# A change to a kernel

A Trainium2 kernel in raw Bass. Each change is traced through the code before it is run; then its result is given, and at the end why.

## The inputs

From the reference program:

~~~python
D_MODEL = 1024
BATCH = 1
SEQ = 128
DEPTH = 2
DEC_BATCH = 1
DEC_SEQ = 512
PAST_LEN = 128
GRID_W = 64
ML_HEADS = 4
ML_HEAD_DIM = 128
ML_WIDTH = ML_HEADS * ML_HEAD_DIM
ML_CHUNK = 64
CV_WIDTH = 512
CV_TAPS = 3
NA_HEADS = 8
NA_HEAD_DIM = 64
NA_WIDTH = NA_HEADS * NA_HEAD_DIM
NA_WIN_ROWS = 8
NA_WIN_COLS = 16
NA_QBLOCK = 16
NA_KBAND = 32
N_BRANCH = 3
N_EXPERTS = 16
EC_CAPACITY_FACTOR = 2
MOE_FF = 1024
ROPE_BASE = 10000.0
NORM_EPS = 1e-6
PROJ_SIZES = (ML_WIDTH, ML_WIDTH, ML_WIDTH, ML_WIDTH, 2 * ML_HEADS, 2 * ML_HEADS,
              CV_WIDTH, CV_WIDTH, CV_WIDTH, NA_WIDTH, NA_WIDTH, NA_WIDTH, N_BRANCH * D_MODEL)
PROJ_WIDTH = sum(PROJ_SIZES)
kernel_name = 'hybrid_mlstm_conv_natten_ec_diffusion_step'
~~~

The reference program's inputs, by name, type and shape:

~~~text
x_prompt: float32 [1, 128, 1024]
x_sample: float32 [1, 512, 1024]
c: float32 [1, 1024]
cache_ctx_k: float32 [1, 2, 128, 8, 64]
cache_ctx_v: float32 [1, 2, 128, 8, 64]
state_mlstm_c: float32 [1, 2, 2, 4, 128, 128]
state_mlstm_n: float32 [1, 2, 2, 4, 128]
state_mlstm_m: float32 [1, 2, 2, 4]
c_ctx: float32 [1024]
ada_w: float32 [2, 1024, 6144]
ada_b: float32 [2, 6144]
norm1_g: float32 [2, 1024]
norm2_g: float32 [2, 1024]
w_in: float32 [2, 1024, 8208]
b_in: float32 [2, 8208]
ml_fbias: float32 [2, 2, 4]
ml_out_g: float32 [2, 512]
cv_w: float32 [2, 3, 512]
na_q_g: float32 [2, 64]
na_k_g: float32 [2, 64]
na_rpb: float32 [2, 8, 15, 31]
w_pa: float32 [2, 512, 1024]
w_pb: float32 [2, 512, 1024]
w_pc: float32 [2, 512, 1024]
w_o: float32 [2, 1024, 1024]
w_router: float32 [2, 1024, 16]
w_gate: float32 [2, 16, 1024, 1024]
w_up: float32 [2, 16, 1024, 1024]
w_down: float32 [2, 16, 1024, 1024]
~~~

## The kernel

This version passes the check below. Parts that the changes do not touch are left out, as marked.

~~~python
import concourse.bass as bass
from concourse import mybir
# ... lines 3 to 8 stand in the diff
P = 128
D = 1024
KD = D // P
DEPTH = 2
TP, TS = 128, 512
T = TP + TS
HALF = T // 2
NTILE = T // P
# ... lines 17 to 20 left out
WB = 512
KB = WB // P
NBLK, QB, KBAND = 4, 16, 32
NE, FF = 16, 1024
CAP_P, CAP_S = 2 * TP // NE, 2 * TS // NE
CAP = CAP_S + CAP_P
NPAIR = NE // 2
# ... lines 28 to 33 left out
C_CB, C_CC, C_CH = 2064, 2576, 3088
C_NQ, C_NK, C_NV, C_GT = 3600, 4112, 4624, 5136
PROJ = C_GT + 3 * D
# ... lines 37 to 39 left out
NPRM = Q_BV + 2 * WB
B_MQ, B_MK, B_MO, B_CB, B_CC, B_CH, B_NQ, B_NK, B_GT = 0, 4, 12, 16, 20, 24, 28, 32, 40
K_ID, K_ONE, K_BLK, K_ROT, K_COS, K_SIN = 0, 128, 256, 384, 512, 1024
# ... lines 43 to 55 stand in the diff
class Signal:
    def __init__(self, sem, per_layer, unit=1):
        self.sem, self.per_layer, self.unit = sem, per_layer, unit
    def at(self, l, k):
        return self.sem, (l * self.per_layer + k) * self.unit
# ... lines 61 to 73 stand in the diff
        par = sb("par", [P, NPRM])
        rowpar = sb("rowpar", [8, 4])
        silu_c = sb("silu_c", [P, KD, 2])
        mod = sb("mod", [P, 48, 2])
        a1 = sb("a1", [P, KD, 2])
        a2 = sb("a2", [P, KD, 2])
        eps = sb("eps", [P, 1])
        acol = sb("acol", [P, 2, NTILE, 8])
        wr = sb("wr", [P, KD, NE])
        wg16 = sb("wg16", [P, KD, 16])
        gq = sb("gq", [P, 1])
        rbias = sb("rbias", [8, 1])
        wend = sb("wend", [P, 8])
# ... lines 87 to 99 stand in the diff
            return a.rearrange("p (%s) -> p %s" % (" ".join(names), " ".join(names)),
                               **{c: s for c, s in zip(names, shape)})
        ident = cst[:, K_ID:K_ID + P]
        ones = cst[:, K_ONE:K_ONE + P]
        blkones = cst[:, K_BLK:K_BLK + P]
        rotate = cst[:, K_ROT:K_ROT + P]
        cosT = cst[:, K_COS:K_COS + TS]
        sinT = cst[:, K_SIN:K_SIN + TS]
# ... lines 108 to 113 stand in the diff
        y_cv = view(Y_TOP - 2 * KB * T, KB, T)
        mq = view(0, HM, T)
        mk = view(2560, HM, T)
        mv = view(5120, NTILE, WB)
# ... lines 118 to 141 left out
        cks = view(NA_C, KB, P)
# ... lines 143 to 145 left out
        assert NA_C + 2560 <= Y_TOP - KB * T
        cc_t = view(5120, KB, T)
        u_pad = view(7680, T + 4)
        conv_t = view(8324, T)
# ... lines 150 to 181 stand in the diff
        x_sq = signal("x_sq", 2 * KD)
        x_ss = signal("x_ss", 2)
        x_root = signal("x_root", 2)
# ... lines 185 to 247 left out
        pick_ready = signal("pick_ready", NPAIR)
        gated_ready = signal("gated_ready", NPAIR)
        scat_ps = signal("scat_ps", NPAIR)
        scat_ready = signal("scat_ready", NPAIR)
        gather_ps = signal("gather_ps", 3 * NPAIR)
        xg_ready = signal("xg_ready", 3 * NPAIR)
        up_ps = signal("up_ps", 2 * NE)
        silu_ready = signal("silu_ready", 2 * NE)
# ... lines 256 to 261 stand in the diff
        pe_passed = semaphore("pe_passed")
        dve_passed = semaphore("dve_passed")
        pool_passed = semaphore("pool_passed")
# ... lines 265 to 278 left out
        U_CV = unit("cv", 3 * KB)
        U_MG = unit("mg", 2 * 3 * KD)
        U_WO = unit("dve", KD)
# ... lines 282 to 290 left out
        def bank(u):
            return 2 * (u % 4)
# ... lines 293 to 301 left out
        SEG = [(0, TP), (TP, T)]
        steps = [(g, hd, d) for g in range(2) for hd in range(HM) for d in range(2)]
        e_before = [0]
        for g, _, _ in steps:
            e_before.append(e_before[-1] + (4 if g else 1))
        def stiles(g, d):
            if g == 0:
                return [(0, 0, P)]
            if d == 0:
# ... lines 311 to 316 stand in the diff
            def load(l, q, src, i=None, j=None):
                s = (q if i is None else j) % NSLOT
                before = l * SLOT_LAYER[s] + slot_uses(q)
                if i is not None:
                    before = before + i * (PAIR_CHUNKS // NSLOT)
                sp.wait_ge(slot_used[s], before + 1)
# ... lines 323 to 350 stand in the diff
            pool.dma_start(cst[:, :], const).then_inc(start_in, 16)
            pool.dma_start(silu_c[:, :, :], cond.rearrange("(k p) c -> p k c", p=P)).then_inc(start_in, 16)
            with pool.Fori(0, DEPTH) as l:
# ... lines 354 to 361 left out
                pool.sem_inc(pool_passed, 1)
                pool.dma_start(new_m[l, 0:HM, :], rowM[0:HM, 0, TP - 1:TP]).then_inc(state_out.sem, 16)
                pool.dma_start(new_m[l, HM:8, :], rowM[HM:8, 1, 0:1]).then_inc(state_out.sem, 16)
                pool.wait_ge(*state_copied.at(l, 8))
                pool.sem_inc(pool_passed, 1)
                pool.dma_start(new_cn[l, :, :, :].rearrange("g d v -> d g v"), cout).then_inc(state_out.sem, 16)
                pool.wait_ge(*h_done.at(l, 16))
                pool.sem_inc(pool_passed, 1)
                pool.dma_start(cks[:, :, :], ckT[l, :, :].rearrange("(j p) t -> p j t", p=P)).then_inc(ctx_in.sem, 16)
                pool.dma_start(cvs, cv[l, :, :]).then_inc(ctx_in.sem, 16)
                for t in range(NTILE):
                    pool.wait_ge(*nv_staged.at(l, t + 1))
                    pool.sem_inc(pool_passed, 1)
                    if t == 0:
                        pool.wait_ge(*head_normed.at(l, 12))
                        pool.sem_inc(pool_passed, 1)
# ... lines 378 to 386 left out
                pool.sem_inc(pool_passed, 1)
# ... lines 388 to 400 left out
                for s in range(8):
# ... lines 402 to 408 left out
                    if 1 <= s <= 6:
                        pool.wait_ge(*score_max.at(l, s + 2))
                        pool.sem_inc(pool_passed, 1)
                        bias_load(s + 1)
                    if s in (3, 5):
                        pool.wait_ge(*att_ps.at(l, (s - 1) // 2 + 1))
                        pool.sem_inc(pool_passed, 1)
# ... lines 416 to 424 left out
        def _(pe):
            def chunk(l, q, n, i=None, j=None):
                s = (q if i is None else j) % NSLOT
                before = l * SLOT_LAYER[s] + slot_uses(q)
                if i is not None:
                    before = before + i * (PAIR_CHUNKS // NSLOT)
                pe.wait_ge(slot_landed[s], (before + 1) * 16)
                return s, ring[:, s, :].rearrange("p (k n) -> p k n", n=n)
# ... lines 433 to 435 left out
            def tile_unit(l, u, weights, acts, nk):
                free_unit(l, u)
                for half in range(2):
                    for k in range(nk):
                        last = pe.matmul(ps[:, bank(u) + half, 0:HALF], weights(k),
# ... lines 441 to 464 stand in the diff
                    pe.wait_ge(*emptied(l, u0 - HM + i))
                    pe.matmul(ps[:, bank(u0 + i), :], rotate, src[:, i, TP:T], start=True, stop=True)\
                        .then_inc(unit_full.sem, 1)
            def head_sums(l, u0, n0, lhs, tmp):
                for i in range(KB):
# ... lines 470 to 483 stand in the diff
                    for half in range(2):
                        last = pe.matmul(ps[:, 2 + half, 0:HALF], ones, h[:, k, half * HALF:(half + 1) * HALF],
                                         start=(k == 0), stop=(k == KD - 1))
                last.then_inc(x_ss.sem, 1)
            def mlstm(l):
                def scores(s):
# ... lines 490 to 493 left out
                    lo, hi = SEG[g]
# ... lines 495 to 498 left out
                def broadcasts(s):
                    g, hd, d = steps[s]
                    lo, hi = SEG[g]
# ... lines 502 to 508 left out
                def sums(s):
                    g, hd, d = steps[s]
                    lo, hi = SEG[g]
# ... lines 512 to 552 left out
            def attention(l):
# ... lines 554 to 572 left out
                def outputs(s):
# ... lines 574 to 576 left out
                    def turn(a):
                        r = 4 * s + a
                        pe.wait_ge(*prob_ready.at(l, r + 1))
                        if r >= 2:
                            pe.wait_ge(*probT_ready.at(l, r - 1))
                        for i in range(nt):
                            last = pe.transpose(ps[:, 4 + r % 2, i * P:(i + 1) * P],
                                                prob[:, s % 2, a, i * P:(i + 1) * P], ident)
                        last.then_inc(probT_ps.sem, 1)
# ... lines 586 to 606 left out
                    for a in range(4):
                        if a < 3:
                            turn(a + 1)
# ... lines 610 to 612 left out
                for s in range(10):
                    if s == 2:
                        pe.wait_ge(*ctx_in.at(l, 2))
                    scores(s)
                    if s:
# ... lines 618 to 631 stand in the diff
                        pe.wait_ge(*yml_ready.at(l, KB))
                    if b == 1:
# ... lines 634 to 655 stand in the diff
                for t in range(NTILE):
                    for k in range(KD):
                        last = pe.matmul(ps[:, 0, t * NE:(t + 1) * NE], h[:, k, t * P:(t + 1) * P], wr[:, k, :],
                                         start=(k == 0), stop=(k == KD - 1))
                last.then_inc(logit_ps.sem, 1)
                for n in range(2 * NTILE):
# ... lines 662 to 673 left out
                pe.sem_inc(pe_passed, 1)
# ... lines 675 to 678 left out
            def experts(l, i):
                n = l * NPAIR + i
                pe.wait_ge(pick_ready.sem, n + 1)
                for dt in range(KD):
                    out = ps[:, dt // 3, (dt % 3) * 2 * CAP:(dt % 3 + 1) * 2 * CAP]\
                        .rearrange("p (e c) -> p e c", e=2)
                    for t in range(1, NTILE):
                        last = pe.matmul(out[:, :, 0:CAP_S], h_tok[:, t, dt * P:(dt + 1) * P],
                                         pick_s[:, t - 1, :, :], start=(t == 1), stop=(t == NTILE - 1))
                    last = pe.matmul(out[:, :, CAP_S:CAP], h_tok[:, 0, dt * P:(dt + 1) * P],
                                     pick_p[:, :, 0:CAP_P], start=True, stop=True)
# ... lines 690 to 692 left out
                for t in range(NTILE - 1):
                    pe.transpose(ps[:, 7, t * P:(t + 1) * P],
# ... lines 695 to 733 stand in the diff
                    q = 7 if dt % 2 == 0 else 5
                    if dt >= 2:
                        pe.wait_ge(x_added.sem, KD * n + dt - 1)
                    pe.matmul(ps[:, b, :], y_s[:, dt * P:(dt + 1) * P], scat_s, start=True, stop=True)
                    pe.matmul(ps[:, q, 0:TP], y_p[0:64, dt * P:(dt + 1) * P], scat_p[0:64, :],
                              start=True, stop=True).then_inc(spread_ps.sem, 1)
# ... lines 740 to 750 stand in the diff
                rope_rows(l, U_RQ, mq, 0)
                project(l, R_MK, U_MK)
                rope_rows(l, U_RK, mk, HM)
                project_tokens(l, R_MV, U_MV)
# ... lines 755 to 765 left out
                pe.sem_inc(pe_passed, 1)
# ... lines 767 to 782 left out
                pe.wait_ge(*emptied(l, U_NV + NTILE - 1))
# ... lines 784 to 794 left out
                pe.sem_inc(pe_passed, 1)
# ... lines 796 to 798 left out
        def _(act):
# ... lines 800 to 831 left out
            def head_roots(l, u0, tmp, scale):
                for i in range(KB):
                    empty(l, u0 + i, tmp[:, i, :], eps[:, :], ACT.Sqrt, scale)
                    act.drain()
                    act.sem_inc(root_ready.sem, 1)
            def mlstm(l):
                for s, (g, hd, d) in enumerate(steps):
# ... lines 839 to 848 left out
                    lo, hi = SEG[g]
# ... lines 850 to 893 left out
            act.wait_ge(start_in, 48)
            act.activation(silu_c[:, :, :], silu_c[:, :, :], ACT.Silu).then_inc(cond_ready, 1)
# ... lines 896 to 901 stand in the diff
                    empty(l, U_MQ + i, mq[:, i, :], bcol(B_MQ + i))
                for i in range(HM):
# ... lines 904 to 919 left out
                for u0, us, b0, dst in ((U_NQ, U_SQ, B_NQ, nq), (U_NK, U_SK, B_NK, nk)):
# ... lines 921 to 926 left out
                    if dst is nk:
                        act.wait_ge(*head_normed.at(l, HM + KB))
# ... lines 929 to 942 left out
                act.activation(aff[:, :, :], aff[:, :, :], ACT.Exp).then_inc(logit_exp.sem, 1)
                for n in range(2 * NTILE):
                    t, half = n // 2, n % 2
                    act.wait_ge(*tok_ps.at(l, n + 1))
                    act.activation(h_tok[:, t, half * 512:(half + 1) * 512], ps[:, 4 + n % 4, :], ACT.Copy)\
                        .then_inc(tok_copied.sem, 1)
                with act.Fori(0, NPAIR) as i:
                    n = l * NPAIR + i
# ... lines 951 to 964 stand in the diff
                                           ps[0:CAP_S, half, :], ACT.Copy)
                            act.activation(y_p[32 * e:32 * e + CAP_P, half * 512:(half + 1) * 512],
                                           ps[CAP_S:CAP, half, :], ACT.Copy).then_inc(down_copied.sem, 1)
                act.wait_ge(*layer_x.at(l, 1))
        @block.vector
        def _(dve):
            def root_x(l, r):
# ... lines 972 to 974 left out
                for k in range(KD):
                    dve.tensor_tensor(h[:, k, :], x[:, k, :], rstd[:, :], ALU.mult).then_inc(x_normed.sem, 1)
            def rope(l, u0, dst):
                for i in range(HM):
                    dve.wait_ge(*unit_full.at(l, u0 + i + 1))
                    dve.tensor_tensor(rope_tmp, ps[:, bank(u0 + i), :], sinT, ALU.mult).then_inc(dve_emptied.sem, 1)
                    dve.tensor_tensor(dst[:, i, TP:T], dst[:, i, TP:T], cosT, ALU.mult)
                    dve.drain()
                    dve.tensor_tensor(dst[:, i, TP:T], dst[:, i, TP:T], rope_tmp, ALU.add).then_inc(roped.sem, 1)
# ... lines 984 to 1015 left out
            def mlstm(l):
                def weights(s):
                    g, hd, d = steps[s]
                    lo, hi = SEG[g]
# ... lines 1020 to 1043 left out
                def divide(s):
                    g, hd, d = steps[s]
                    lo, hi = SEG[g]
# ... lines 1047 to 1056 left out
                    if d == 0:
                        dve.tensor_tensor(y_ml[:, hd, lo:hi], ps[:, 6, 0:n], e, ALU.mult).then_inc(h_done.sem, 1)
# ... lines 1059 to 1087 left out
            def attention(l):
                def maxima(s):
# ... lines 1090 to 1095 left out
                    for a in range(4):
                        dve.wait_ge(*score_ps.at(l, 4 * s + a + 1))
                        dve.sem_inc(dve_passed, 1)
# ... lines 1099 to 1104 left out
                def scale(s):
# ... lines 1106 to 1109 left out
                    for a in range(4):
                        dve.tensor_scalar(prob[:, s % 2, a, 0:w], prob[:, s % 2, a, 0:w], rs[:, s % 2, a:a + 1],
                                          None, ALU.mult).then_inc(prob_ready.sem, 1)
                def copy_out(nb):
                    dve.wait_ge(*att_ps.at(l, nb + 1))
                    src = ps[:, 6 + nb % 2, :].rearrange("p (j q) -> p j q", j=KB)
                    if nb == 0:
                        dve.tensor_copy(y_na[:, :, 0:TP], src).then_inc(att_copied.sem, 1)
# ... lines 1118 to 1130 left out
            def convolution(l):
# ... lines 1132 to 1135 left out
                for i in range(KB):
                    dve.wait_ge(*emptied(l, U_CV + 3 * i))
                    u = U_CV + 3 * i + 1
                    dve.wait_ge(*unit_full.at(l, u + 1))
                    dve.scalar_tensor_tensor(cols(conv_t), pair_ps(u), par[:, Q_BIN + B_CH + i:Q_BIN + B_CH + i + 1],
                                             cols(cc_t[:, i, :]), ALU.add, ALU.mult).then_inc(dve_emptied.sem, 1)
# ... lines 1142 to 1157 left out
                    dve.scalar_tensor_tensor(cols(y_cv[:, i, :]), pair_ps(u),
                                             par[:, Q_BIN + B_CB + i:Q_BIN + B_CB + i + 1], cols(conv_t),
                                             ALU.add, ALU.mult).then_inc(dve_emptied.sem, 1)
                    dve.drain()
                    dve.sem_inc(conv_done.sem, 1)
            def merge(l):
                for i in range(3 * KD):
                    dt = i % KD
                    dve.wait_ge(*emptied(l, U_MG + 2 * i))
                    dve.wait_ge(*unit_full.at(l, U_MG + 2 * i + 2))
# ... lines 1168 to 1174 left out
                    dve.sem_inc(merged_ready.sem, 1)
            def mix_in(l):
# ... lines 1177 to 1187 left out
                dve.sem_inc(x_mixed.sem, KD)
            def route(l):
# ... lines 1190 to 1200 left out
                dve.tensor_tensor(aff[:, :, :], aff[:, :, :], smax[:, :, None].to_broadcast([P, NTILE, NE]),
                                  ALU.mult).then_inc(aff_ready.sem, 1)
# ... lines 1203 to 1222 left out
                dve.tensor_scalar(pos_r[0:NE, :], pos_r[0:NE, :], -1.0, None, ALU.add).then_inc(pos_ready.sem, 1)
# ... lines 1224 to 1228 left out
            def experts(l, i):
# ... lines 1230 to 1234 left out
                pos_p = posT[:, 0, bass.ds(2 * i, 2)][:, :, None].to_broadcast(con)
                aff_p = aff[:, 0, bass.ds(2 * i, 2)][:, :, None].to_broadcast(con)
                dve.tensor_tensor(pick_s[:, :, :, :], iota[:, None, None, :].to_broadcast(lat), pos_s, ALU.is_equal)
                dve.tensor_tensor(pick_p[:, :, :], iota[:, None, 0:32].to_broadcast(con), pos_p, ALU.is_equal)\
                    .then_inc(pick_ready.sem, 1)
                dve.drain()
                dve.tensor_tensor(gated_s[:, :, :, :], pick_s[:, :, :, :], aff_s, ALU.mult)
                dve.tensor_tensor(gated_p[:, :, :], pick_p[:, :, :], aff_p, ALU.mult).then_inc(gated_ready.sem, 1)
# ... lines 1243 to 1256 stand in the diff
                    q = 7 if dt % 2 == 0 else 5
                    dve.scalar_tensor_tensor(x[:, dt, TP:T], ps[:, b, :], mod[:, 40 + dt, 1:2], x[:, dt, TP:T],
                                             ALU.mult, ALU.add)
                    dve.scalar_tensor_tensor(x[:, dt, 0:TP], ps[:, q, 0:TP], mod[:, 40 + dt, 0:1], x[:, dt, 0:TP],
                                             ALU.mult, ALU.add).then_inc(x_added.sem, 1)
# ... lines 1262 to 1264 left out
            with dve.Fori(0, DEPTH) as l:
                dve.wait_ge(*params_in.at(l, 5))
                dve.wait_ge(*mod_ps.at(l, 1))
# ... lines 1268 to 1271 left out
                for a, c, g in ((a1, 8, Q_G1), (a2, 32, Q_G2)):
                    dve.scalar_tensor_tensor(a[:, :, :], mod[:, c:c + 8, :], 1.0,
                                             par[:, g:g + 8][:, :, None].to_broadcast([P, 8, 2]),
                                             ALU.add, ALU.mult).then_inc(scale_ready.sem, 1)
# ... lines 1276 to 1290 left out
                for t in range(NTILE):
# ... lines 1292 to 1296 left out
                    dve.sem_inc(nv_staged.sem, 1)
# ... lines 1298 to 1300 left out
                dve.sem_inc(bias_zeroed.sem, 1)
# ... lines 1302 to 1309 left out
                dve.sem_inc(layer_x.sem, 1)
# ... lines 1311 to 1316 left out
    half = 32
# ... lines 1318 to 1382 left out
        aps.append(nc.dram_tensor(n, v.shape, mybir.dt.from_np(v.dtype), kind="ExternalInput").ap())
# ... lines 1384 to 1396 left out
~~~

## The check

Each version is built for the chip and then run in the instruction-level simulator with its race detector on. The run must end, and the outputs must be finite and agree with the reference within bounds. A version can fail by a data race, a semaphore race, a deadlock, NaN or inf, wrong values, a read of memory that it has not written, or a refusal by the build. The simulator fills memory that was never written with NaN and refuses most reads of bytes that still belong to an earlier tile. The race detector takes semaphore waits and drains, with what follows from them, as order. Queue order serves between TensorE's matmuls and transposes, except in the row-tile case below; on another engine it does not order a compute instruction's write after an earlier compute instruction's read, whatever the distance. It also counts as data races, when nothing orders them, two engines on one PSUM bank and 32-partition quadrant, reads included; two matmuls from different row tiles of one tiling mode into one bank and quadrant; and two Pool instructions in which different Q7 cores both read or both write the same 16 partitions, the cores being counted from each operand's start partition. A wait on an engine's compute instruction covers its earlier compute instructions. Most reads of SBUF or PSUM bytes last written under another tensor's name are refused, padding included.

## Change 1, to the kernel above

~~~diff
--- before.py
+++ after.py
@@ -3,6 +3,7 @@
 from contextlib import ExitStack
 import numpy as np
 F32 = mybir.dt.float32
+F32R = mybir.dt.float32r
 ALU = mybir.AluOpType
 ACT = mybir.ActivationFunctionType
 AX = mybir.AxisListType
@@ -43,13 +44,17 @@
 K_TRI, K_MASK, K_IOTA = 1536, 1792, 1920
 NCONST = 1984
 NSLOT = 4
-ADA_CHUNKS = 6 * D // 512
-(R_MQ, R_MK, R_MV, R_MO, R_NQ, R_NK, R_NV, R_CC, R_CH, R_CB) = range(ADA_CHUNKS, ADA_CHUNKS + 10)
-R_MERGE = R_CB + 1
-R_O = R_MERGE + 9
-R_END = R_O + 2
+CHUNK = 2048
+CC = CHUNK // KD
+ADA_CHUNKS = 6 * D // CC
+(R_MQ, R_MK, R_MV, R_MO, R_NQ, R_NK, R_NV) = range(ADA_CHUNKS, ADA_CHUNKS + 14, 2)
+R_CONV = R_NV + 2
+R_MERGE = R_CONV + 6
+R_O = R_MERGE + 18
+R_END = R_O + 4
 R_EXP = -(-R_END // NSLOT) * NSLOT
-PAIR_CHUNKS = 12
+EXP_CHUNKS = 12
+PAIR_CHUNKS = 2 * EXP_CHUNKS
 def slot_uses(q):
     return sum(1 for c in range(q % NSLOT, q, NSLOT) if c < R_END or c >= R_EXP)
 SLOT_LAYER = [slot_uses(R_EXP + NPAIR * PAIR_CHUNKS + s) for s in range(NSLOT)]
@@ -61,13 +66,15 @@
 def step_program(nc, xT, cond, const, prm, rowp, biasT, ckT, cv, c0, ada_w, w_in, w_pa, w_pb, w_pc,
                  w_o, w_router, w_gate, w_up, w_down, yT, new_k, new_v, new_cn, new_m, nv_dram):
     with ExitStack() as ctx:
-        def sb(name, shape):
-            return ctx.enter_context(nc.sbuf_tensor(name, shape, F32))
+        def sb(name, shape, dtype=F32):
+            return ctx.enter_context(nc.sbuf_tensor(name, shape, dtype))
         def signal(name, per_layer, unit=1):
             return Signal(ctx.enter_context(nc.semaphore(name)), per_layer, unit)
         def semaphore(name):
             return ctx.enter_context(nc.semaphore(name))
-        ring = sb("ring", [P, NSLOT, 4096])
+        ring = sb("ring", [P, NSLOT, CHUNK])
+        w_hi = sb("w_hi", [P, 2, CHUNK], F32R)
+        w_lo = sb("w_lo", [P, 2, CHUNK], F32R)
         x = sb("x", [P, KD, T])
         h = sb("h", [P, KD, T])
         cst = sb("cst", [P, NCONST])
@@ -87,13 +94,21 @@
         mx = sb("mx", [P, 2, 4])
         rs = sb("rs", [P, 2, 4])
         rstd = sb("rstd", [P, T])
-        ARENA = 21760
-        arena = sb("arena", [P, ARENA])
+        ARENA, FF_WORDS = 21760, 13312
+        arena_space = ExitStack()
+        arena = arena_space.enter_context(nc.sbuf_tensor("arena", [P, ARENA], F32))
+        arena_space.close()
+        arena_ff = sb("arena_ff", [P, FF_WORDS])
+        xg_hi = sb("xg_hi", [P, KD, 2, CAP], F32R)
+        xg_lo = sb("xg_lo", [P, KD, 2, CAP], F32R)
+        act_hi = sb("act_hi", [P, 2, KD, CAP], F32R)
+        act_lo = sb("act_lo", [P, 2, KD, CAP], F32R)
+        ctx.enter_context(nc.sbuf_tensor("arena_rest", [P, ARENA - FF_WORDS - 4 * 2 * KD * CAP], F32))
         ps = ctx.enter_context(nc.psum_tensor("ps", [P, 8, 512], F32))
-        def view(at, *shape):
+        def view(at, *shape, store=arena, size=ARENA):
             n = int(np.prod(shape))
-            assert at + n <= ARENA
-            a = arena[:, at:at + n]
+            assert at + n <= size
+            a = store[:, at:at + n]
             if len(shape) == 1:
                 return a
             names = "abcd"[:len(shape)]
@@ -108,6 +123,7 @@
         iota = cst[:, K_IOTA:K_IOTA + CAP_S]
         def tri(d):
             return cst[:, K_TRI + d * P:K_TRI + (d + 1) * P]
+        mod_row = view(0, 2, 512)[0:2, :, :]
         Y_TOP = ARENA - KB * T
         y_ml = view(Y_TOP, KB, T)
         y_na = view(Y_TOP - KB * T, KB, T)
@@ -150,32 +166,35 @@
         merged = view(0, KD, T)
         gate_t = view(9728, 2, T)
         prod_t = view(11008, T)
-        h_tok = view(0, NTILE, D)
-        aff = view(5120, NTILE, NE)
-        posT = view(5200, NTILE, NE)
-        smax = view(5280, NTILE)
-        affT = view(5312, T)
-        work = view(5952, T)
-        mask_r = view(6592, T)
-        pos_r = view(7232, T)
-        top8 = view(7872, 8)
-        pick_s = view(7936, NTILE - 1, 2, CAP_S)
-        pick_p = view(8448, 2, 32)
-        gated_s = view(8512, NTILE - 1, 2, CAP_S)
-        gated_p = view(9024, 2, 32)
-        scat_s = view(9088, TS)
-        scat_p = view(9600, TP)
-        xg = view(9728, KD, 2, CAP)
-        act_t = view(11008, 2, KD, CAP)
-        silu_t = view(12288, 2, 4, CAP)
-        y_s = view(12928, D)
-        y_p = view(13952, D)
+        def ff(at, *shape):
+            return view(at, *shape, store=arena_ff, size=FF_WORDS)
+        h_tok = ff(0, NTILE, D)
+        aff = ff(5120, NTILE, NE)
+        posT = ff(5200, NTILE, NE)
+        smax = ff(5280, NTILE)
+        affT = ff(5312, T)
+        work = ff(5952, T)
+        mask_r = ff(6592, T)
+        pos_r = ff(7232, T)
+        top8 = ff(7872, 8)
+        pick_s = ff(7936, NTILE - 1, 2, CAP_S)
+        pick_p = ff(8448, 2, 32)
+        gated_s = ff(8512, NTILE - 1, 2, CAP_S)
+        gated_p = ff(9024, 2, 32)
+        scat_s = ff(9088, TS)
+        scat_p = ff(9600, TP)
+        silu_t = ff(9728, 512)
+        y_s = ff(10240, D)
+        y_p = ff(11264, D)
+        act_row = ff(12288, 2, 512)
         slot_landed = [semaphore(f"slot{s}_landed") for s in range(NSLOT)]
         slot_used = [semaphore(f"slot{s}_used") for s in range(NSLOT)]
         start_in = semaphore("start_in")
         cond_ready = semaphore("cond_ready")
         consts_set = semaphore("consts_set")
         params_in = signal("params_in", 5, 16)
+        mod_row_ps = signal("mod_row_ps", ADA_CHUNKS // 2)
+        mod_row_copied = signal("mod_row_copied", ADA_CHUNKS // 2)
         mod_ps = signal("mod_ps", 1)
         mod_ready = signal("mod_ready", 1)
         scale_ready = signal("scale_ready", 2)
@@ -256,6 +275,12 @@
         act_ready = signal("act_ready", 2 * NE)
         down_ps = signal("down_ps", 2 * NE)
         down_copied = signal("down_copied", 2 * NE)
+        actT_ps = signal("actT_ps", 2 * NE)
+        actT_hi = signal("actT_hi", 2 * NE)
+        actT_ready = signal("actT_ready", 2 * NE)
+        xg_hi_ready = signal("xg_hi_ready", 3 * NPAIR)
+        hi_ready = semaphore("hi_ready")
+        half_used = [semaphore(f"split{b}_used") for b in range(2)]
         spread_ps = signal("spread_ps", KD * NPAIR)
         x_added = signal("x_added", KD * NPAIR)
         stored = semaphore("stored")
@@ -311,6 +336,8 @@
                 return [(i, i * P, TS) for i in range(4)]
             return [(i, 0, (i + 1) * P) for i in (3, 2, 1, 0)]
         asteps = [(None, 0), (None, 1)] + [(n, g) for n in range(NBLK) for g in range(2)]
+        expert_chunks = [(w, kh, nh) for nh in range(2) for w in (w_gate, w_up) for kh in range(2)] + \
+                        [(w_down, kh, nh) for kh in range(2) for nh in range(2)]
         block = ctx.enter_context(nc.Block())
         @block.sync
         def _(sp):
@@ -323,28 +350,33 @@
                 n = src.shape[2]
                 dst = ring[:, s, :].rearrange("p (k n) -> p k n", n=n)
                 sp.dma_start(dst, src).then_inc(slot_landed[s], 16)
-            def rows_of(w, c, n=512):
+            def rows_of(w, c, n=CC):
                 return w.rearrange("(k p) n -> p k n", p=P)[:, :, c:c + n]
             with sp.Fori(0, DEPTH) as l:
                 ada_l = ada_w[l, :, :]
                 win_l = w_in[l, :, :]
                 for q in range(ADA_CHUNKS):
-                    load(l, q, rows_of(ada_l, 512 * q))
+                    load(l, q, rows_of(ada_l, CC * q))
                 for q, c in ((R_MQ, C_MQ), (R_MK, C_MK), (R_MV, C_MV), (R_MO, C_MO), (R_NQ, C_NQ),
-                             (R_NK, C_NK), (R_NV, C_NV), (R_CC, C_CC), (R_CH, C_CH), (R_CB, C_CB)):
-                    load(l, q, rows_of(win_l, c))
+                             (R_NK, C_NK), (R_NV, C_NV)):
+                    for j in range(2):
+                        load(l, q + j, rows_of(win_l, c + CC * j))
+                for j in range(2):
+                    for b, c in enumerate((C_CC, C_CH, C_CB)):
+                        load(l, R_CONV + 3 * j + b, rows_of(win_l, c + CC * j))
                 for b, w in enumerate((w_pa, w_pb, w_pc)):
-                    load(l, R_MERGE + 3 * b, rows_of(w[l, :, :], 0, D))
                     for j in range(2):
-                        load(l, R_MERGE + 3 * b + 1 + j, rows_of(win_l, C_GT + b * D + 512 * j))
-                for j in range(2):
-                    load(l, R_O + j, rows_of(w_o[l, :, :], 512 * j))
+                        load(l, R_MERGE + 6 * b + j, rows_of(w[l, :, :], 512 * j, 512))
+                    for j in range(4):
+                        load(l, R_MERGE + 6 * b + 2 + j, rows_of(win_l, C_GT + b * D + CC * j))
+                for j in range(4):
+                    load(l, R_O + j, rows_of(w_o[l, :, :], CC * j))
                 with sp.Fori(0, NPAIR) as i:
                     for e in range(2):
-                        for j, (w, half) in enumerate(((w_gate, 0), (w_up, 0), (w_gate, 1), (w_up, 1),
-                                                       (w_down, 0), (w_down, 1))):
-                            load(l, R_EXP + 6 * e + j, rows_of(w[l, 2 * i + e, :, :], 512 * half),
-                                 i, 6 * e + j)
+                        for j, (w, kh, nh) in enumerate(expert_chunks):
+                            load(l, R_EXP + EXP_CHUNKS * e + j,
+                                 rows_of(w[l, 2 * i + e, 512 * kh:512 * (kh + 1), :], 512 * nh, 512),
+                                 i, EXP_CHUNKS * e + j)
         @block.gpsimd
         def _(pool):
             pool.dma_start(x[:, :, :], xT.rearrange("(k p) t -> p k t", p=P)).then_inc(start_in, 16)
@@ -441,24 +473,27 @@
                                          acts(k)[:, half * HALF:(half + 1) * HALF],
                                          start=(k == 0), stop=(k == nk - 1))
                 return last.then_inc(unit_full.sem, 1)
-            def project(l, q, u0, stride=1):
-                s, w = chunk(l, q, 512)
-                for f in range(4):
-                    last = tile_unit(l, u0 + stride * f, lambda k: w[:, k, f * P:(f + 1) * P],
-                                     lambda k: h[:, k, :], KD)
-                release(s)
+            def project(l, q, u0):
+                for j in range(2):
+                    s, w = chunk(l, q + j, CC)
+                    for f in range(2):
+                        last = tile_unit(l, u0 + 2 * j + f, lambda k: w[:, k, f * P:(f + 1) * P],
+                                         lambda k: h[:, k, :], KD)
+                    release(s)
             def release(s):
                 pe.drain()
                 pe.sem_inc(slot_used[s], 1)
             def project_tokens(l, q, u0):
-                s, w = chunk(l, q, 512)
+                two = [chunk(l, q + j, CC) for j in range(2)]
                 for t in range(NTILE):
                     free_unit(l, u0 + t)
-                    for k in range(KD):
-                        last = pe.matmul(ps[:, bank(u0 + t), :], h[:, k, t * P:(t + 1) * P], w[:, k, :],
-                                         start=(k == 0), stop=(k == KD - 1))
+                    for j, (s, w) in enumerate(two):
+                        for k in range(KD):
+                            last = pe.matmul(ps[:, bank(u0 + t), j * CC:(j + 1) * CC], h[:, k, t * P:(t + 1) * P],
+                                             w[:, k, :], start=(k == 0), stop=(k == KD - 1))
                     last.then_inc(unit_full.sem, 1)
-                release(s)
+                for s, _ in two:
+                    release(s)
             def rope_rows(l, u0, src, first):
                 for i in range(HM):
                     free_unit(l, u0 + i)
@@ -470,14 +505,28 @@
                     pe.wait_ge(*sq_ready.at(l, n0 + i + 1))
                     tile_unit(l, u0 + i, lambda k: lhs, lambda k: tmp[:, i, :], 1)
             def modulation(l):
+                def turn(r):
+                    pe.wait_ge(*mod_row_copied.at(l, r + 1))
+                    pe.sem_inc(pe_passed, 1)
+                    for f in range(4):
+                        last = pe.transpose(ps[:, 0, 2 * (4 * r + f):2 * (4 * r + f) + 2],
+                                            mod_row[:, r % 2, f * P:(f + 1) * P], ident[0:2, 0:2])
+                    return last
                 for q in range(ADA_CHUNKS):
-                    s, w = chunk(l, q, 512)
-                    for f in range(4):
-                        for k in range(KD):
-                            last = pe.matmul(ps[:, 0, 2 * (4 * q + f):2 * (4 * q + f) + 2],
-                                             w[:, k, f * P:(f + 1) * P], silu_c[:, k, :],
-                                             start=(k == 0), stop=(k == KD - 1))
+                    s, w = chunk(l, q, CC)
+                    r = q // 2
+                    if q % 2 == 0 and r >= 2:
+                        pe.wait_ge(*mod_row_copied.at(l, r - 1))
+                    for k in range(KD):
+                        last = pe.matmul(ps[0:2, 4 + r % 2, (q % 2) * CC:(q % 2 + 1) * CC], silu_c[:, k, :],
+                                         w[:, k, :], start=(k == 0), stop=(k == KD - 1))
                     last.then_inc(slot_used[s], 1)
+                    if q % 2:
+                        pe.drain()
+                        pe.sem_inc(mod_row_ps.sem, 1)
+                        if r:
+                            turn(r - 1)
+                turn(ADA_CHUNKS // 2 - 1).then_inc(mod_ps.sem, 1)
             def x_sums(l, r):
                 for k in range(KD):
                     pe.wait_ge(*x_sq.at(l, r * KD + k + 1))
@@ -618,14 +667,15 @@
                         outputs(s - 1)
                 outputs(9)
             def convolution(l):
-                slots = [chunk(l, q, 512) for q in (R_CC, R_CH, R_CB)]
-                for f in range(KB):
-                    for j, (s, w) in enumerate(slots):
-                        tile_unit(l, U_CV + 3 * f + j, lambda k: w[:, k, f * P:(f + 1) * P],
-                                  lambda k: h[:, k, :], KD)
-                pe.drain()
-                for s, _ in slots:
-                    pe.sem_inc(slot_used[s], 1)
+                for j in range(2):
+                    slots = [chunk(l, R_CONV + 3 * j + b, CC) for b in range(3)]
+                    for f in range(2):
+                        for b, (s, w) in enumerate(slots):
+                            tile_unit(l, U_CV + 3 * (2 * j + f) + b, lambda k: w[:, k, f * P:(f + 1) * P],
+                                      lambda k: h[:, k, :], KD)
+                    pe.drain()
+                    for s, _ in slots:
+                        pe.sem_inc(slot_used[s], 1)
             def merge(l):
                 for b, y in enumerate((y_ml, y_cv, y_na)):
                     if b == 0:
@@ -634,22 +684,24 @@
                         pe.wait_ge(*conv_done.at(l, KB))
                     if b == 2:
                         pe.wait_ge(*att_copied.at(l, 5))
-                    sp_, wp = chunk(l, R_MERGE + 3 * b, D)
-                    for j in range(2):
-                        sg, wgt = chunk(l, R_MERGE + 3 * b + 1 + j, 512)
-                        for f in range(4):
-                            dt = 4 * j + f
+                    wp = [chunk(l, R_MERGE + 6 * b + j, 512) for j in range(2)]
+                    for j in range(4):
+                        sg, wgt = chunk(l, R_MERGE + 6 * b + 2 + j, CC)
+                        for f in range(2):
+                            dt = 2 * j + f
                             u = U_MG + 2 * (b * KD + dt)
                             tile_unit(l, u, lambda k: wgt[:, k, f * P:(f + 1) * P], lambda k: h[:, k, :], KD)
-                            tile_unit(l, u + 1, lambda k: wp[:, k, dt * P:(dt + 1) * P], lambda k: y[:, k, :], KB)
+                            tile_unit(l, u + 1, lambda k: wp[dt // 4][1][:, k, dt % 4 * P:(dt % 4 + 1) * P],
+                                      lambda k: y[:, k, :], KB)
                         release(sg)
-                    release(sp_)
+                    for s, _ in wp:
+                        release(s)
             def mix_out(l):
                 pe.wait_ge(*merged_ready.at(l, 24))
-                for j in range(2):
-                    s, w = chunk(l, R_O + j, 512)
-                    for f in range(4):
-                        tile_unit(l, U_WO + 4 * j + f, lambda k: w[:, k, f * P:(f + 1) * P],
+                for j in range(4):
+                    s, w = chunk(l, R_O + j, CC)
+                    for f in range(2):
+                        tile_unit(l, U_WO + 2 * j + f, lambda k: w[:, k, f * P:(f + 1) * P],
                                   lambda k: merged[:, k, :], KD)
                     release(s)
             def route(l):
@@ -695,39 +747,51 @@
                                  gated_s[:, t, :, :].rearrange("p e c -> p (e c)"), ident)
                 pe.transpose(ps[0:64, 3, 0:TP], gated_p[:, :, :].rearrange("p e c -> p (e c)"), ident)\
                     .then_inc(scat_ps.sem, 1)
+                pe.wait_ge(xg_ready.sem, 3 * n + 3)
+                pe.wait_ge(scat_ready.sem, n + 1)
                 for e in range(2):
                     m = n * 2 + e
-                    for half in range(2):
-                        c = 6 * e + 2 * half
-                        sg, wg = chunk(l, R_EXP + c, 512, i, c)
-                        su, wu = chunk(l, R_EXP + c + 1, 512, i, c + 1)
-                        if half == 0 and e == 0:
-                            pe.wait_ge(xg_ready.sem, 3 * n + 3)
-                            pe.wait_ge(scat_ready.sem, n + 1)
-                        if half == 0 and e == 1:
-                            pe.wait_ge(act_ready.sem, 2 * m - 1)
-                        if half == 1 and e == 1:
-                            pe.wait_ge(act_ready.sem, 2 * m)
-                        for b, w, s in ((3 + 2 * half, wg, sg), (4 + 2 * half, wu, su)):
-                            for f in range(4):
-                                for k in range(KD):
-                                    last = pe.matmul(ps[:, b, f * CAP:(f + 1) * CAP], w[:, k, f * P:(f + 1) * P],
-                                                     xg[:, k, e, :], start=(k == 0), stop=(k == KD - 1))
-                            last.then_inc(slot_used[s], 1)
-                        pe.drain()
-                        pe.sem_inc(up_ps.sem, 1)
-                    for half in range(2):
-                        c = 6 * e + 4 + half
-                        s, w = chunk(l, R_EXP + c, 512, i, c)
-                        pe.wait_ge(act_ready.sem, 2 * m + 1 + 1)
-                        if e == 1:
-                            pe.wait_ge(down_copied.sem, 2 * m - 1 + half)
-                        for f in range(KD):
-                            last = pe.matmul(ps[0:CAP, half, :], act_t[:, e, f, :], w[:, f, :],
-                                             start=(f == 0), stop=(f == KD - 1))
-                        last.then_inc(slot_used[s], 1)
-                        pe.drain()
-                        pe.sem_inc(down_ps.sem, 1)
+                    def turn_act(half):
+                        pe.wait_ge(act_ready.sem, 2 * m + half + 1)
+                        for f in range(4):
+                            last = pe.transpose(ps[:, 7, f * CAP:(f + 1) * CAP],
+                                                act_row[0:CAP, half, f * P:(f + 1) * P], ident[0:CAP, 0:CAP])
+                        last.then_inc(actT_ps.sem, 1)
+                    for c, (w, kh, nh) in enumerate(expert_chunks):
+                        q = EXP_CHUNKS * e + c
+                        s = q % NSLOT
+                        pe.wait_ge(slot_used[s], l * SLOT_LAYER[s] + slot_uses(R_EXP + q) + 1
+                                   + i * (PAIR_CHUNKS // NSLOT) + 1)
+                        hi = w_hi[:, q % 2, :].rearrange("p (k n) -> p k n", k=4)
+                        lo = w_lo[:, q % 2, :].rearrange("p (k n) -> p k n", k=4)
+                        if c == 8:
+                            pe.wait_ge(actT_ready.sem, 2 * m + 1)
+                        if c == 10:
+                            pe.wait_ge(actT_ready.sem, 2 * m + 2)
+                        if e == 1 and c in (8, 9):
+                            pe.wait_ge(down_copied.sem, 2 * m - 1 + nh)
+                        if c < 8:
+                            b = 3 + 2 * nh + (w is w_up)
+                            a_hi, a_lo = xg_hi[:, :, e, :], xg_lo[:, :, e, :]
+                        else:
+                            b = nh
+                            a_hi, a_lo = act_hi[:, e, :, :], act_lo[:, e, :, :]
+                        for k in range(4):
+                            kk = 4 * kh + k
+                            for part, (a, ww) in enumerate(((a_hi, hi), (a_hi, lo), (a_lo, hi))):
+                                last = pe.matmul(ps[0:CAP, b, :], a[:, kk, :], ww[:, k, :],
+                                                 start=(kk == 0 and part == 0), stop=(kk == KD - 1 and part == 2))
+                        last.then_inc(half_used[q % 2], 1)
+                        if c in (3, 7):
+                            pe.drain()
+                            pe.sem_inc(up_ps.sem, 1)
+                        if c in (10, 11):
+                            pe.drain()
+                            pe.sem_inc(down_ps.sem, 1)
+                        if c == 5:
+                            turn_act(0)
+                        if c == 8:
+                            turn_act(1)
                 pe.wait_ge(down_copied.sem, 4 * n + 4)
                 for dt in range(KD):
                     b = 2 if dt % 2 == 0 else 6
@@ -740,11 +804,11 @@
                 pe.wait_ge(x_added.sem, KD * n + KD)
             for s in range(NSLOT):
                 pe.sem_inc(slot_used[s], 1)
+            for b in range(2):
+                pe.sem_inc(half_used[b], 1)
             pe.wait_ge(cond_ready, 1)
             with pe.Fori(0, DEPTH) as l:
                 modulation(l)
-                pe.drain()
-                pe.sem_inc(mod_ps.sem, 1)
                 x_sums(l, 0)
                 pe.wait_ge(*h_ready.at(l, KD))
                 project(l, R_MQ, U_MQ)
@@ -896,6 +960,10 @@
             act.wait_ge(consts_set, 1)
             with act.Fori(0, DEPTH) as l:
                 act.wait_ge(*params_in.at(l, 5))
+                for r in range(ADA_CHUNKS // 2):
+                    act.wait_ge(*mod_row_ps.at(l, r + 1))
+                    act.activation(mod_row[:, r % 2, :], ps[0:2, 4 + r % 2, :], ACT.Copy)\
+                        .then_inc(mod_row_copied.sem, 1)
                 square_x(l, 0)
                 norm_x(l, 0)
                 for i in range(HM):
@@ -951,14 +1019,27 @@
                     for j in range(3):
                         act.wait_ge(gather_ps.sem, 3 * n + j + 1)
                         w = 3 if j < 2 else 2
-                        act.activation(xg[:, 3 * j:3 * j + w, :, :].rearrange("p a e c -> p (a e c)"),
-                                       ps[:, j, 0:w * 2 * CAP], ACT.Copy).then_inc(xg_ready.sem, 1)
+                        act.activation(xg_hi[:, 3 * j:3 * j + w, :, :].rearrange("p a e c -> p (a e c)"),
+                                       ps[:, j, 0:w * 2 * CAP], ACT.Copy).then_inc(xg_hi_ready.sem, 1)
                     for e in range(2):
                         m = 2 * n + e
-                        for half in range(2):
-                            act.wait_ge(up_ps.sem, 2 * m + half + 1)
-                            act.activation(silu_t[:, half, :, :].rearrange("p f c -> p (f c)"),
-                                           ps[:, 3 + 2 * half, 0:4 * CAP], ACT.Silu).then_inc(silu_ready.sem, 1)
+                        for c in range(EXP_CHUNKS):
+                            q = EXP_CHUNKS * e + c
+                            s = q % NSLOT
+                            act.wait_ge(slot_landed[s], (l * SLOT_LAYER[s] + slot_uses(R_EXP + q)
+                                                         + i * (PAIR_CHUNKS // NSLOT) + 1) * 16)
+                            act.wait_ge(half_used[q % 2], n * (PAIR_CHUNKS // 2) + q // 2 + 1)
+                            act.activation(w_hi[:, q % 2, :], ring[:, s, :], ACT.Copy).then_inc(hi_ready, 1)
+                            if c in (5, 9):
+                                half = (c - 5) // 4
+                                act.wait_ge(up_ps.sem, 2 * m + half + 1)
+                                act.activation(silu_t[0:CAP, :], ps[0:CAP, 3 + 2 * half, :], ACT.Silu)\
+                                    .then_inc(silu_ready.sem, 1)
+                            if c in (7, 10):
+                                half = (c - 7) // 3
+                                act.wait_ge(actT_ps.sem, 2 * m + half + 1)
+                                act.activation(act_hi[:, e, 4 * half:4 * half + 4, :].rearrange("p f c -> p (f c)"),
+                                               ps[:, 7, 0:4 * CAP], ACT.Copy).then_inc(actT_hi.sem, 1)
                         for half in range(2):
                             act.wait_ge(down_ps.sem, 2 * m + half + 1)
                             act.activation(y_s[64 * e:64 * e + CAP_S, half * 512:(half + 1) * 512],
@@ -1243,14 +1324,34 @@
                 dve.wait_ge(scat_ps.sem, n + 1)
                 dve.tensor_copy(scat_s, ps[:, 7, :])
                 dve.tensor_copy(scat_p[0:64, :], ps[0:64, 3, 0:TP]).then_inc(scat_ready.sem, 1)
+                for j in range(3):
+                    w = 3 if j < 2 else 2
+                    at = slice(3 * j, 3 * j + w)
+                    dve.wait_ge(xg_hi_ready.sem, 3 * n + j + 1)
+                    dve.tensor_tensor(xg_lo[:, at, :, :].rearrange("p a e c -> p (a e c)"),
+                                      ps[:, j, 0:w * 2 * CAP],
+                                      xg_hi[:, at, :, :].rearrange("p a e c -> p (a e c)").bitcast(F32),
+                                      ALU.subtract).then_inc(xg_ready.sem, 1)
                 for e in range(2):
                     m = 2 * n + e
-                    for half in range(2):
-                        dve.wait_ge(silu_ready.sem, 2 * m + half + 1)
-                        dve.tensor_tensor(act_t[:, e, 4 * half:4 * half + 4, :].rearrange("p f c -> p (f c)"),
-                                          ps[:, 4 + 2 * half, 0:4 * CAP],
-                                          silu_t[:, half, :, :].rearrange("p f c -> p (f c)"), ALU.mult)\
-                            .then_inc(act_ready.sem, 1)
+                    for c in range(EXP_CHUNKS):
+                        q = EXP_CHUNKS * e + c
+                        dve.wait_ge(hi_ready, n * PAIR_CHUNKS + q + 1)
+                        dve.tensor_tensor(w_lo[:, q % 2, :], ring[:, q % NSLOT, :], w_hi[:, q % 2, :].bitcast(F32),
+                                          ALU.subtract).then_inc(slot_used[q % NSLOT], 1)
+                        if c in (5, 9):
+                            half = (c - 5) // 4
+                            dve.wait_ge(silu_ready.sem, 2 * m + half + 1)
+                            dve.tensor_tensor(act_row[0:CAP, half, :], ps[0:CAP, 4 + 2 * half, :], silu_t[0:CAP, :],
+                                              ALU.mult).then_inc(act_ready.sem, 1)
+                        if c in (7, 10):
+                            half = (c - 7) // 3
+                            dve.wait_ge(actT_hi.sem, 2 * m + half + 1)
+                            at = slice(4 * half, 4 * half + 4)
+                            dve.tensor_tensor(act_lo[:, e, at, :].rearrange("p f c -> p (f c)"),
+                                              ps[:, 7, 0:4 * CAP],
+                                              act_hi[:, e, at, :].rearrange("p f c -> p (f c)").bitcast(F32),
+                                              ALU.subtract).then_inc(actT_ready.sem, 1)
                 for dt in range(KD):
                     dve.wait_ge(spread_ps.sem, KD * n + dt + 1)
                     b = 2 if dt % 2 == 0 else 6
~~~

### Trace

1. The hunks, in order.
   - F32R is added.
   - CHUNK=2048 and CC=256 halve each ring chunk, and the chunk numbers and PAIR_CHUNKS are renumbered.
   - `sb` takes a dtype. `ring` shrinks, and `w_hi` and `w_lo` appear.
   - `arena` is closed, and `arena_ff`, `xg_hi/lo`, `act_hi/lo` and `arena_rest` are laid over its bytes.
   - `mod_row` is added, and the expert views move to `ff`.
   - New semaphores appear: mod_row_ps, mod_row_copied, actT_*, xg_hi_ready, hi_ready and half_used.
   - The SP loads are re-cut.
   - PE: `project`, `project_tokens`, `modulation`, `convolution`, `merge`, `mix_out` and `experts` are rewritten.
   - ACT copies mod rows and writes the hi parts. DVE writes the lo parts and frees expert slots.

2. Space. The ring was 4*4096*4 = 64 KiB. It is now 32 KiB, with w_hi and w_lo at 16 KiB each, so 64 KiB again. In the arena, 13312 + 4*1280 = 18432 words, and the rest is 3328, which makes 21760. Growth is nil.

3. Chunk numbers. ADA_CHUNKS = 6144/256 = 24. The seven names take 24, 26, ..., 36. R_CONV = 38, R_MERGE = 44, R_O = 62, R_END = 66, R_EXP = 68. The loads cover 24 + 14 + 6 + 18 + 4 = 66 chunks, so the count agrees. Expert chunks start on slot 0, and 24/4 = 6 uses per slot per pair.

4. Modulation. Does `mod_row` or bank 4/5 get overwritten too early? For r=2 PE waits on `mod_row_copied.at(l, 1)`, so row 0 has left bank 4. ACT's copy for r=2 waits on mod_row_ps 3, which is posted after a drain that follows `turn(0)`, so the old row has been transposed. At r=11, `turn(10)` waits for 11 copies, and the final `turn(11)` carries mod_ps. `ident` has landed, since ACT waits `start_in, 48` before cond_ready. This closes.

5. Projections. `project` holds one slot at a time. `project_tokens` holds two chunks, 28 and 29 for R_MV (slots 0 and 1), and asks for no other chunk before releasing both. Its two column halves form consecutive groups in one bank. The Trainium skill's PSUM page says that `first_mm` clears bits and not data, so the finished half stays. Closed.

6. Convolution. At j=0 chunks 38, 39, 40 sit in slots 2, 3, 0. They are released before j=1 asks for 41, 42, 43 in slots 1, 2, 3. At most three slots are held, and nothing waits on a held slot.

7. Merge. Which slots are held while others are requested? `wp = [chunk(l, R_MERGE + 6 * b + j, 512) for j in range(2)]` takes, at b=0, chunks 44 and 45, in slots 0 and 1. The loop then runs `sg, wgt = chunk(l, R_MERGE + 6 * b + 2 + j, CC)` for j in range(4), which is chunks 46, 47, 48, 49, in slots 2, 3, 0, 1.
   - j=0: chunk 46, slot 2, used and released.
   - j=1: chunk 47, slot 3, used and released.
   - j=2: chunk 48, slot 0. PE waits on slot_landed[0] for (uses before 48 + 1)*16.

8. Can chunk 48 land? SP's `load` runs `sp.wait_ge(slot_used[s], before + 1)` first. For q=48 in layer 0, `slot_uses(48)` counts 0, 4, ..., 44, which is 12, so SP needs slot_used[0] >= 13. The start gives 1, and chunks 0, 4, ..., 40 give 11, so the value stands at 12. The thirteenth comes only from releasing chunk 44.

9. Where is chunk 44 released? `for s, _ in wp: release(s)` stands at the indentation of `for j in range(4)`, after the loop and not inside it. `release(sg)` frees slots 2 and 3 only. PE is in order and is blocked at j=2 on chunk 48, so it never reaches that release. SP is blocked on slot_used[0] before it can issue chunk 48.

10. Could another increment supply the missing count? The other sources of slot_used are the start increments, the modulation `then_inc`, the releases of the earlier projections and the convolution, the later releases of the merge and `mix_out`, and DVE in `experts`. The earlier ones are counted in the 12, the later releases stand behind the wait on which PE is blocked, and the DVE ones come after the merge in the same layer. None can fire. In the removed form one `wp` chunk and two gate chunks took three of four slots, so no slot came round. With two plus four chunks on four slots, slot 0 does come round.

11. Experts, briefly. For w_hi, ACT waits half_used[q%2] >= q//2 + 1 in the first pair. At q=9 that is 5, the initial 1 plus chunks 1, 3, 5, 7. DVE waits on hi_ready, and PE on slot_used, before reading. A later DVE increment on the same slot needs half_used from PE, so PE's wait cannot be overrun. `turn_act(1)` rewrites bank 7 after chunk 8's wait on actT_ready 2m+1, so DVE has read it. The single `silu_t` is rewritten only after up_ps for the next half, which PE posts after `turn_act(0)` saw act_ready. The bank 0 partial of chunk 8 resumes at chunk 10 with chunk 9 in bank 1, so no start flag touches it. These close.

12. Names. `mod_row` is written under `arena` before each read, also in layer 1 after `arena_ff` used those bytes. The zeroing of the unwritten `y_p` rows is in left-out lines. DVE subtracts take at most one PSUM input. The Trainium skill does not say whether an F32R operand has further limits on the PE, and nothing printed shows a refusal.

13. Weighing. The printed waits form a closed cycle at the first merge of layer 0, on every schedule: PE waits for chunk 48 to land, SP waits for slot 0 to be freed, and slot 0 is freed by PE only past that wait. No race or uninitialised read was found earlier. The remaining doubt is a build refusal over F32R. The forecast is that the run stops with PE and SP waiting on each other.

Verdict before the run: it deadlocks (chance of passing: 3 in 100).

### Result

The version deadlocked.

~~~text
DeadlockException: Deadlock detected!
simulate(): machine quiescent with 6 timeline(s) still parked — deadlock:
  Core 0: SP waits for PE, PE waits for SP.
  The program has branches, so an instruction said to be still to come may never run.
  Core 0: SP is stuck at I-13332 (FusedRegOps, just before kernel.py:352): slot0_used (Sem104) is 12 and must be >= 13. PE I-1799 (Matmult, kernel.py:521) adds 1 on each pass of its loop, and PE is stuck in that loop at I-13914; 22 more instructions would add to it.
  Core 0: PE is stuck at I-13914 (FusedRegOps, just before kernel.py:472): slot0_landed (Sem100) is 192 and must be >= 208. SP I-66 (DMACopy, kernel.py:352) adds 16 on each pass of its loop, and SP is stuck in that loop at I-13332; 22 more instructions would add to it.
  Core 0: DVE is stuck at I-14620 (FusedRegOps, just before kernel.py:1250): act_emptied (Sem124) is 40 and must be >= 41. ACT I-8046 (Activation, kernel.py:881) adds 1 on each pass of its loop, and ACT is stuck in that loop at I-9177; 59 more instructions would add to it.
  Core 0: ACT is stuck at I-9177 (Activation, kernel.py:881): unit_full (Sem123) is 72 and must be >= 73. PE I-2422 (Matmult, kernel.py:472) adds 1 on each pass of its loop, and PE is stuck in that loop at I-13914; 119 more instructions would add to it.
  Core 0: PL is stuck at I-1764 (RegisterAlu, just before kernel.py:451): layer_x (Sem122) is 0 and must be >= 1. DVE I-13216 (EventSemaphore) would add 1, but comes 334 instructions after I-14620, where DVE is stuck.
~~~

## Trying a fix

Steps 7 to 10 found it. SP's slot0_used, 12 against 13, is chunk 48 waiting for chunk 44's release; PE's slot0_landed, 192 against 208, is that same chunk not landed. A repair must free each `wp` half after its last use, before slot 0 comes round.

~~~diff
--- before.py
+++ after.py
@@ -367,7 +367,8 @@
                 for b, w in enumerate((w_pa, w_pb, w_pc)):
                     for j in range(2):
-                        load(l, R_MERGE + 6 * b + j, rows_of(w[l, :, :], 512 * j, 512))
-                    for j in range(4):
-                        load(l, R_MERGE + 6 * b + 2 + j, rows_of(win_l, C_GT + b * D + CC * j))
+                        load(l, R_MERGE + 6 * b + 3 * j, rows_of(w[l, :, :], 512 * j, 512))
+                        for f in range(2):
+                            load(l, R_MERGE + 6 * b + 3 * j + 1 + f,
+                                 rows_of(win_l, C_GT + b * D + CC * (2 * j + f)))
                 for j in range(4):
                     load(l, R_O + j, rows_of(w_o[l, :, :], CC * j))
@@ -685,16 +686,18 @@
                     if b == 2:
                         pe.wait_ge(*att_copied.at(l, 5))
-                    wp = [chunk(l, R_MERGE + 6 * b + j, 512) for j in range(2)]
                     for j in range(4):
-                        sg, wgt = chunk(l, R_MERGE + 6 * b + 2 + j, CC)
+                        q = R_MERGE + 6 * b + 3 * (j // 2)
+                        if j % 2 == 0:
+                            sp_, wp = chunk(l, q, 512)
+                        sg, wgt = chunk(l, q + 1 + j % 2, CC)
                         for f in range(2):
                             dt = 2 * j + f
                             u = U_MG + 2 * (b * KD + dt)
                             tile_unit(l, u, lambda k: wgt[:, k, f * P:(f + 1) * P], lambda k: h[:, k, :], KD)
-                            tile_unit(l, u + 1, lambda k: wp[dt // 4][1][:, k, dt % 4 * P:(dt % 4 + 1) * P],
+                            tile_unit(l, u + 1, lambda k: wp[:, k, dt % 4 * P:(dt % 4 + 1) * P],
                                       lambda k: y[:, k, :], KB)
                         release(sg)
-                    for s, _ in wp:
-                        release(s)
+                        if j % 2:
+                            release(sp_)
             def mix_out(l):
                 pe.wait_ge(*merged_ready.at(l, 24))
~~~

Each group is now one `wp` half and its two gate chunks, consecutive on four slots, and the half is released before the next is requested. At most two slots are held. Both sides use the same numbers, the total stays 18 chunks, and `dt % 4` picks the column block within the half. The simulated build was reached, so a refusal is less likely. The risk left is the expert phase, which never ran: its semaphores retrace cleanly, but F32R accuracy and left-out lines remain. Chance of passing: 77 in 100.

The patched version passed the check.

The run confirms that both the merge and the expert phase finish within the check's bounds; the patched version was not run on a chip. The patch cures the fault and gives up no part of the change. "before slot 0 comes round" does not fit each `wp` half: chunk 45 had to be free before slot 1 came round for chunk 49, and after the patch chunk 47, in slot 3, is still held when chunk 48 is requested.

## Why change 1 failed

A consumer that works in program order and releases its ring chunks itself may request a chunk only if the previous chunk in that slot is released earlier in its own order. The rule comes from the code's own waits, `slot_used` in SP's `load` and `slot_landed` in PE's `chunk`. Before the change a branch of the merge spanned three chunks, fewer than the ring's slots. A chip would hang too: the hang page of the Trainium skill lists an unsatisfiable set of semaphore waits as a cause.

The trace in hindsight. The forecast was right. Steps 7 to 10 decided it, and they hold.

Step 11 covers the experts only in part, and step 12 leaves `y_p` zeroing to unprinted lines and F32R limits open. The first run deadlocked before any expert work, so it did not test the expert code or the zeroing; it does settle that the build accepts the F32R operands. The pass of the patched version covers both as far as the check goes, since the patch touches the merge alone.

To carry over. When chunks of a slot ring are re-cut, list for each consumer which slots it holds at every further request, and check that no requested chunk maps to a slot whose release comes later in that same consumer's program order.
